# A change to a kernel

A Trainium2 kernel in Tile. Each change is traced through the code before it is run; then its result is given, and at the end why.

## The inputs

From the reference program:

~~~python
D_MODEL = 1024
BATCH = 1
SEQ = 2048
DEPTH = 1
CHUNK = 64
Q_BLOCK = 2 * CHUNK
N_META = 16
HEAD_DIM = 64
SB_HEADS = 8
SB_WIDTH = SB_HEADS * HEAD_DIM
LRU_WIDTH = D_MODEL - SB_WIDTH
LRU_BLOCKS = 8
LRU_BLOCK_DIM = LRU_WIDTH // LRU_BLOCKS
LRU_C = 8.0
LRU_CONV = 4
D_FF = 2816
FFN_CONV = 3
IN_COLS = 3 * SB_WIDTH + 2 * LRU_WIDTH
EPS = 1e-6
kernel_name = "hymba_stickbreak_rglru_convffn"
_drawn_inputs = setup_inputs
def setup_inputs(seed: int = 0) -> dict:
    key = jax.random.key(seed)
    ks = jax.random.split(key, 24)
    f32 = jnp.float32
    def nrm(k, shape, scale):
        return jax.random.normal(k, shape, f32) * scale
    a8 = jax.random.uniform(ks[12], (DEPTH, LRU_WIDTH), f32, 0.9, 0.999)
    a_base = a8 ** (1.0 / LRU_C)
    lru_lambda = jnp.log(a_base) - jnp.log1p(-a_base)
    return {
        "x": nrm(ks[0], (BATCH, SEQ, D_MODEL), 1.0),
        "meta_tokens": nrm(ks[1], (N_META, D_MODEL), 1.0),
        "norm1_g": 1.0 + nrm(ks[2], (DEPTH, D_MODEL), 0.01),
        "w_in": nrm(ks[3], (DEPTH, D_MODEL, IN_COLS), D_MODEL ** -0.5),
        "q_norm_g": 1.0 + nrm(ks[4], (DEPTH, HEAD_DIM), 0.01),
        "k_norm_g": 1.0 + nrm(ks[5], (DEPTH, HEAD_DIM), 0.01),
        "conv_w": nrm(ks[6], (DEPTH, LRU_CONV, LRU_WIDTH), LRU_CONV ** -0.5),
        "conv_b": nrm(ks[7], (DEPTH, LRU_WIDTH), 0.01),
        "w_rg_a": nrm(ks[8], (DEPTH, LRU_BLOCKS, LRU_BLOCK_DIM, LRU_BLOCK_DIM), LRU_BLOCK_DIM ** -0.5),
        "b_rg_a": nrm(ks[9], (DEPTH, LRU_WIDTH), 0.01),
        "w_rg_i": nrm(ks[10], (DEPTH, LRU_BLOCKS, LRU_BLOCK_DIM, LRU_BLOCK_DIM), LRU_BLOCK_DIM ** -0.5),
        "b_rg_i": nrm(ks[11], (DEPTH, LRU_WIDTH), 0.01),
        "lru_lambda": lru_lambda,
        "w_out": nrm(ks[13], (DEPTH, D_MODEL, D_MODEL), D_MODEL ** -0.5),
        "norm2_g": 1.0 + nrm(ks[14], (DEPTH, D_MODEL), 0.01),
        "w_ffn_in": nrm(ks[15], (DEPTH, D_MODEL, 2 * D_FF), D_MODEL ** -0.5),
        "ffn_conv_w": nrm(ks[16], (DEPTH, FFN_CONV, 2 * D_FF), FFN_CONV ** -0.5),
        "ffn_conv_b": nrm(ks[17], (DEPTH, 2 * D_FF), 0.01),
        "w_ffn_out": nrm(ks[18], (DEPTH, D_FF, D_MODEL), D_FF ** -0.5),
    }
def setup_inputs(seed=0):
    import zlib
    import numpy as np
    out = dict(_drawn_inputs(seed))
    spreads = {}
    factors = {'norm1_g': 8.0,
     'q_norm_g': 51.186,
     'k_norm_g': 45.778,
     'b_rg_a': 47.665,
     'b_rg_i': 37.288,
     'norm2_g': 41.292,
     'ffn_conv_b': 40.565,
     'conv_b': 7.113}
    for name, (base, spread) in spreads.items():
        noise = np.random.default_rng([zlib.crc32(name.encode()), seed]).standard_normal(out[name].shape)
        drawn = base * np.exp(spread * noise) if base else spread * noise
        out[name] = __import__('jax').numpy.asarray(drawn.astype(out[name].dtype))
    for name, factor in factors.items():
        out[name] = (out[name] * factor).astype(out[name].dtype)
    return out
~~~

## The kernel

This version passes the check below. Parts that the changes do not touch are left out, as marked.

~~~python
from contextlib import ExitStack
import concourse.bass as bass
import concourse.tile as tile
from concourse import mybir
from concourse._compat import with_exitstack
from concourse.masks import make_identity
F32 = mybir.dt.float32
F32R = mybir.dt.float32r
BF16 = mybir.dt.bfloat16
AF = mybir.ActivationFunctionType
ALU = mybir.AluOpType
AX = mybir.AxisListType
PSUM = bass.MemoryType.PSUM
P = 128
META = 16
SEQ = 2048
T = META + SEQ
D = 1024
KD = D // P
HEADS = 8
HD = 64
NT = SEQ // P
DFF = 2816
KF = DFF // P
EPS = 1e-6
LRU_C = 8.0
NH = 342
CW = 2 * NH
GELU_C = 0.7978845608028654
NEG = -1e30
def f(ap):
    return ap.bitcast(F32)
def chunks_of(n):
    k = -(-n // 512)
    base = (n // k) // 2 * 2
    sizes = [base] * k
    extra = (n - base * k) // 2
    for i in range(extra):
        sizes[k - 1 - i] += 2
    assert sum(sizes) == n and max(sizes) <= 512
    return sizes
@with_exitstack
def hymba_block(
    ctx: ExitStack,
    tc: tile.TileContext,
    x, meta, g1, w_in, gq, gk, conv_w, conv_b, w_a, b_a, w_i, b_i, lam,
    w_out, g2, w_f, fconv_w, fconv_b, w_fo, out,
):
# ... lines 49 to 52 left out
    def pool(stack, name, bufs=1, side=None, space=None):
        kw = {"reuse_waits": "tile"}
        if side is not None:
            kw["side"] = side
        if space is not None:
            kw["space"] = space
        return stack.enter_context(tc.tile_pool(name=name, bufs=bufs, **kw))
    dram = ctx.enter_context(tc.tile_pool(name="dram", bufs=1, space=bass.MemoryType.DRAM))
    qd = [dram.tile([2, P, T], F32, name=f"qd{j}") for j in range(4)]
    kd = [dram.tile([2, P, T], F32, name=f"kd{j}") for j in range(4)]
    vd = [dram.tile([1 + T, 2, HD], F32, name=f"vd{j}") for j in range(4)]
    od = {g: dram.tile([2, 4, P, META if g < 0 else 2 * P], F32, name=f"od{g + 1}") for g in range(-1, NT // 2)}
    old = dram.tile([4, P, T], F32, name="old")
    hres = dram.tile([SEQ, D], F32, name="hres")
    hnT = dram.tile([P, KD, 3 * CW], F32, name="hnT")
    pd = dram.tile([KF, P, SEQ], F32, name="pd")
    const = pool(ctx, "const", 1)
    ident = const.tile([P, P], F32, name="ident")
    make_identity(nc, ident)
    mhalf = const.tile([P, 4], F32, name="mhalf")
    nc.gpsimd.memset(mhalf, -0.5)
    def split_pool(h, l, src):
        nc.gpsimd.tensor_scalar(h, src, 1.0, 0.0, op0=ALU.mult, op1=ALU.add)
        nc.gpsimd.tensor_tensor(l, src, f(h), op=ALU.subtract)
    def transpose(dst, src):
        n = src.shape[0]
        nc.tensor.transpose(dst, src, ident[:n, :n])
    def mm_meta(ps, sM, mH, mL, first, last):
        if last:
            nc.tensor.matmul(ps[:META], lhsT=sM[:, 0], rhs=mL, start=False, stop=False)
        nc.tensor.matmul(ps[:3 * META], lhsT=sM.rearrange("p a t -> p (a t)"), rhs=mH, start=first, stop=last)
        if not last:
            nc.tensor.matmul(ps[:META], lhsT=sM[:, 0], rhs=mL, start=False, stop=False)
    def mm3(ps, sH, sL, mH, mL, first, last):
        nc.tensor.matmul(ps, lhsT=sH, rhs=mH, start=first, stop=False)
        nc.tensor.matmul(ps, lhsT=sH, rhs=mL, start=False, stop=False)
        nc.tensor.matmul(ps, lhsT=sL, rhs=mH, start=False, stop=last)
    heads = {}
    hb_stack = ExitStack()
    def load_head(hd, hb):
        j, hh = hd // 2, hd % 2
        rows = slice(hh * HD, hh * HD + HD)
        K2 = hb.tile([P, T], F32R, name="K2", tag="K2")
        dv = hb.tile([P, NT + 1, 2, HD], F32R, name="dv", tag="dv")
        nc.gpsimd.memset(f(dv[:, NT]), 0.0)
        cuts = [0, 4, 8, NT]
        for s0, s1 in zip(cuts, cuts[1:]):
            c0 = s0 * P + (META if s0 else 0)
            c1 = s1 * P + META
            for e in range(2):
                nc.sync.dma_start(f(K2[e * HD:(e + 1) * HD, c0:c1]), kd[j][e, rows, c0:c1])
            va = hb.tile([P, 9, HD], F32, name="va", tag="va")
            vb = hb.tile([P, 9, HD], F32, name="vb", tag="vb")
            m = s1 - s0
            for v, o in ((va, 1), (vb, 0)):
                nc.sync.dma_start(v[:, :m], vd[j][o + s0 * P:o + s1 * P, hh].rearrange("(s p) d -> p s d", p=P))
# ... lines 109 to 114 left out
        vl = hb.tile([NT + 1, HD], F32, name="vl", tag="vl")
        nc.sync.dma_start(vl[0:1], vd[j][META:META + 1, hh])
        nc.sync.dma_start(vl[1:], vd[j][META + P:1 + T:P, hh])
        vlT = hb.tile([P, NT + 1], F32, name="vlT", tag="vlT")
# ... lines 119 to 125 left out
    def acc_bank():
        return pmv.tile([P, 512], F32, name="m", tag="m", bufs=3)
    def lru_bank():
        nbank[0] += 1
        if nbank[0] % 4 == 0:
            return pmv.tile([P, 512], F32, name="v", tag="v")
        return acc_bank()
    def tu_bank():
        nbank[0] += 1
        c = "tu"[nbank[0] % 2]
        return ptu.tile([P, 512], F32, name=c, tag=c)
    a1 = pool(hb_stack, "a1", 1, side="right")
    with ExitStack() as A:
        hp = pool(A, "hnT", 1)
        hnH = hp.tile([P, KD, T], F32R, name="hnH")
        hnL = hp.tile([P, KD, T], F32R, name="hnL")
        hnM = hp.tile([P, KD, 3, META], F32R, name="hnM")
# ... lines 143 to 146 left out
        def load_cut(src, n, fast):
            st = wp.tile([P, 3, P], F32, name="wst", tag="wst", bufs=4)
            nc.sync.dma_start(st[:, :n], src)
            h = wp.tile([P, 3, P], F32R, name="wh", tag="wh", bufs=10)
            l = wp.tile([P, 3, P], F32R, name="wl", tag="wl", bufs=10)
            if fast:
                nc.gpsimd.tensor_scalar(h[:, :n], st[:, :n], 1.0, 0.0, op0=ALU.mult, op1=ALU.add)
                nc.vector.tensor_tensor(l[:, :n], st[:, :n], f(h[:, :n]), op=ALU.subtract)
            else:
                split_pool(h[:, :n], l[:, :n], st[:, :n])
            return h, l
        def load_qkv(j, fast=False):
            tiles = [load_cut(w_qkv[:, k, :, j * P:(j + 1) * P], 3, fast) for k in range(KD)]
            return [tuple(t.rearrange("p g c -> p (g c)") for t in hl) for hl in tiles]
        def load_lru(m):
            w = []
            for g in range(2):
                w.append([])
                for k0 in range(0, KD, 3):
                    n = min(3, KD - k0)
                    hl = load_cut(w_lru[:, k0:k0 + n, g, m * P:(m + 1) * P], n, True)
                    w[g] += [tuple(t[:, k] for t in hl) for k in range(n)]
            return w
        def span(i):
            return (META, 0) if i == 0 else (P, META + (i - 1) * P)
        def norm_tile(i, an, g1b):
            n, t0 = span(i)
            xt = an.tile([P, D], F32, name="xt", tag="xt")
# ... lines 175 to 177 left out
            junk = an.tile([P, D], BF16, name="junk", tag="junk", bufs=1)
            ssq = an.tile([P, 1], F32, name="ssq", tag="ssq", bufs=4)
            nc.scalar.activation(junk[:n], xt[:n], AF.Square, accum_out=ssq[:n])
            r = an.tile([P, 1], F32, name="rstd1", tag="rstd1", bufs=4)
# ... lines 182 to 195 left out
        def project(i, w, j):
            n, t0 = span(i)
            pq = (acc_bank() if j == 0 or i % 2 else tu_bank())[:, :384]
            qn = a1.tile([P, 256], F32, name="qn", tag="qn", bufs=2)
# ... lines 200 to 209 left out
            sq = a1.tile([P, 256], F32, name="sq", tag="sq")
            nc.scalar.activation(sq[:n], qk, AF.Square)
            ss = a1.tile([P, 4], F32, name="ss", tag="ss", bufs=2)
            nc.vector.tensor_reduce(ss[:n], sq[:n].rearrange("p (h d) -> p h d", d=HD), axis=AX.X, op=ALU.add)
            r = a1.tile([P, 4], F32, name="rs", tag="rs", bufs=2)
# ... lines 215 to 220 left out
            if i <= 1 or i % 4 == 1:
                vgrp["t"] = a1.tile([P, 4, 2, HD], F32, name="vt", tag="vt", bufs=2)
# ... lines 223 to 238 left out
        def turn(i, j, qn):
            n, t0 = span(i)
            if not grp:
                grp["t0"] = t0
                grp["pT"] = pmv.tile([P, 2, 256], F32, name="v", tag="v")
# ... lines 244 to 249 left out
            for s in range(2):
                hl = a1.tile([P, 2, 256], F32R, name="qk", tag="qk", bufs=2)
# ... lines 252 to 260 left out
        def qkv_run(pairs, w, before, nxt, done=None):
            late = None
            for j in pairs:
                for i in range(NT + 1):
                    before(j, i)
                    qn = project(i, w, j)
                    if late:
                        turn(*late)
                    late = (i, j, qn)
                    if i == 11:
                        if j != pairs[-1]:
                            wn = load_qkv(j + 1)
                        elif nxt is not None:
                            wn = nxt()
                        else:
                            wn = None
                w = wn
            if done:
                done()
            turn(*late)
            return w
        with ExitStack() as A1:
            an = pool(A1, "an", 2, side="right")
            g1b = an.tile([P, D], F32, name="g1b", bufs=1)
# ... lines 285 to 287 left out
            def before(j, i):
                if i == 6:
                    for c in range(4):
                        nc.sync.dma_start(vd[c][0:1].rearrange("o h (a d) -> o (h a) d", d=META), f(hnM[0:1, :, 1]))
                if i + 2 <= NT:
                    norm_tile(i + 2, an, g1b)
                else:
                    A1.close()
            gG = const.tile([P, 1], F32, name="gG")
            gqk = const.tile([P, 2], F32, name="gqk")
# ... lines 298 to 302 left out
        with ExitStack() as A2:
            a2 = pool(A2, "a2", 1, side="right")
            NCH = 344
            SEG = 2 * NCH
            NS = T // SEG
            par = a2.tile([P, 4, 8], F32, name="par")
# ... lines 309 to 313 left out
            sp = a2.tile([P, 4], F32, name="sp")
            z1 = a2.tile([P, 4], F32, name="z1")
            z2 = a2.tile([P, 4], F32, name="z2")
            mx = a2.tile([P, 4], F32, name="mx")
# ... lines 318 to 331 left out
            spn = a2.tile([P, 4], F32, name="spn")
            nc.vector.tensor_scalar(spn, sp, -LRU_C, None, op0=ALU.mult)
            nc.vector.tensor_scalar(sp, sp, 0.5 * LRU_C, None, op0=ALU.mult)
            def load_gates(m):
                row = []
                for nm, wg in (("a", w_a), ("i", w_i)):
                    bd = wp.tile([P, 3, P], F32, name="wst", tag="wst", bufs=4)[:, 0]
                    nc.gpsimd.memset(bd, 0.0)
                    nc.sync.dma_start(bd[0:HD, 0:HD], wg[0, 2 * m])
                    nc.sync.dma_start(bd[HD:P, HD:P], wg[0, 2 * m + 1])
                    h = a2.tile([P, P], F32R, name=f"gw{nm}H", tag=f"gw{nm}H", bufs=1)
                    l = a2.tile([P, P], F32R, name=f"gw{nm}L", tag=f"gw{nm}L", bufs=1)
                    split_pool(h, l, bd)
                    row.append((h, l))
                return row
            def lru_in(m, s, w, gw, halo):
                pm = par[:, m, :]
                xr = a2.tile([P, 3 + SEG], F32, name="xr", tag="xr", bufs=1)
# ... lines 350 to 360 left out
            def lru_gate(m, s, w):
                gy = a2.tile([P, SEG], F32, name="gy", tag="gy", bufs=2)
# ... lines 363 to 368 left out
                y2 = a2.tile([P, SEG], F32, name="y2", tag="y2")
# ... lines 370 to 375 left out
            def lru_conv(m, s, xr):
                pm = par[:, m, :]
                xc = a2.tile([P, SEG], F32, name="xc", tag="xc", bufs=2)
                nc.vector.tensor_scalar(xc, xr[:, 3:3 + SEG], pm[:, 3:4], pm[:, 4:5], op0=ALU.mult, op1=ALU.add)
                for c in (2, 1, 0):
                    nc.vector.scalar_tensor_tensor(xc, xr[:, c:c + SEG], pm[:, c:c + 1], xc, op0=ALU.mult, op1=ALU.add)
                xcH = a2.tile([P, SEG], F32R, name="xcH", tag="xcH")
                xcL = a2.tile([P, SEG], F32R, name="xcL", tag="xcL")
                split_pool(xcH, xcL, xc)
                halo = a2.tile([P, 3], F32, name="halo", tag="halo", bufs=2)
                nc.vector.tensor_copy(halo, xr[:, SEG:SEG + 3])
                return halo, (xc, xcH, xcL)
            def lru_rest(m, s, gw, gy, conv, prev_h):
# ... lines 389 to 391 left out
                for gi in (1, 0):
                    gt = a2.tile([P, SEG], F32, name=f"gt{gi}", tag=f"gt{gi}")
# ... lines 394 to 401 left out
                a0 = a2.tile([P, SEG], F32, name="a0", tag="y2")
                a = r
                nc.scalar.activation(a0, r, AF.Exp, scale=spn[:, m:m + 1])
                nc.scalar.activation(r, r, AF.Tanh, scale=sp[:, m:m + 1])
                nc.scalar.activation(xc, r, AF.Sqrt)
                nc.vector.scalar_tensor_tensor(r, a0, 1.0, r, op0=ALU.add, op1=ALU.mult)
                nc.vector.tensor_tensor(r, r, a0, op=ALU.add)
                nc.vector.scalar_tensor_tensor(a, r, 2.0, a0, op0=ALU.subtract, op1=ALU.mult, reverse0=True)
                nc.vector.scalar_tensor_tensor(xc, a0, 1.0, xc, op0=ALU.add, op1=ALU.mult)
                nc.gpsimd.tensor_tensor(ig, ig, xc, op=ALU.mult)
                nc.vector.tensor_tensor_scan(
                    a, a, ig, initial=0.0 if s == 0 else prev_h,
                    op0=ALU.mult, op1=ALU.add)
                end = a2.tile([P, 1], F32, name="end", tag="end", bufs=2)
                nc.vector.tensor_copy(end, a[:, SEG - 1:SEG])
# ... lines 417 to 421 left out
            for m in range(4):
                gw = load_gates(m)
                for s in range(NS):
# ... lines 425 to 430 left out
                    if s == NS - 2:
                        wn = load_lru(m + 1) if m < 3 else load_qkv(1, fast=True)
                w = wn
            prev_h = lru_rest(*late, prev_h)
        hbE = pool(hb_stack, "hbE", 1, side="right")
        hq = pool(hb_stack, "hq", 1, side="right")
        def before(j, i):
            if j == 2 and i == 0:
                heads[0] = load_head(0, hbE)
        qkv_run([1, 2, 3], w, before, None, A.close)
    fp = pool(ctx, "fw", 1)
    fw = fp.tile([P, 4, 2 * KF], F32, name="fw")
    mM = fp.tile([P, KD, 3, META], F32R, name="mM")
    nc.gpsimd.memset(f(mM), 0.0)
    mB = [fp.tile([P, KD, P], F32R, name=f"mB{a}") for a in range(2)]
    wo_stack = ExitStack()
    wop = pool(wo_stack, "wo", 1)
    woH = wop.tile([P, KD, D], F32R, name="woH")
    woL = wop.tile([P, KD, D], F32R, name="woL")
    def mix(mH, mL, src, t0, n):
        g, c0 = (-1, 0) if t0 < META else divmod(t0 - META, 2 * P)
        for a, d in enumerate((od[g][0, :, :, c0:c0 + n], od[g][1, :, :, c0:c0 + n], old[:, :, t0:t0 + n])):
            nc.sync.dma_start(src[a], d.rearrange("k p t -> p k t"))
        nc.vector.tensor_tensor(src[0], src[0], src[1], op=ALU.add)
        for ks, m in ((slice(0, 4), src[0]), (slice(4, 8), src[2])):
            nc.scalar.copy(mH[:, ks], m)
            nc.vector.tensor_tensor(mL[:, ks], m, f(mH[:, ks]), op=ALU.subtract)
    with ExitStack() as B:
        wl = pool(B, "wlow", 1)
        hbO = pool(B, "hbO", 1)
        wk = pool(B, "wk", 1)
        mask = wk.tile([P, 512], BF16, name="mask")
        nc.gpsimd.memset(mask[:, :512 - P], 0.0)
        nc.gpsimd.memset(mask[:, 512 - P:], 1.0)
        nc.gpsimd.affine_select(
            out=mask[:, 512 - P:], in_=mask[:, 512 - P:], pattern=[[1, P]], compare_op=ALU.is_ge,
            fill=0.0, base=0, channel_multiplier=-1,
        )
        G = 2
        LOW = META + 8 * P
        def load_q(head, t0, n):
            j, rows = head[:2]
            q2 = hq.tile([P, 2, G * P], F32R, name="q2", tag="q2", bufs=4)
            for e in range(2):
                nc.sync.dma_start(f(q2[e * HD:(e + 1) * HD, :, :n]), qd[j][:, rows, t0:t0 + n].rearrange("s d t -> d s t"))
            return q2
        def products_of(head, i, q2, qc):
            K2 = head[2]
            rn, t0 = (META, 0) if i < 0 else (P, META + i * P)
            n = t0 + rn
            low = n <= LOW
            kp = (wl if low else wk).tile([P, (LOW if low else T) + 112], F32, name="kp", tag="kp", bufs=4)
            if i >= 0:
                nc.gpsimd.memset(kp[:, n:n + 112], 0.0)
            sizes = chunks_of(n)
            hi = n
# ... lines 487 to 501 left out
            return kp
        def evac(h, l, src):
            nc.scalar.copy(h, src)
            nc.vector.tensor_tensor(l, src, f(h), op=ALU.subtract)
        def store_o(head, av, i0, t0, m):
            j, rows, vlT = head[0], head[1], head[4]
            ov = a1.tile([P, G * P], F32, name="qn", tag="qn", bufs=2)
            for c in range(0, m, P):
                e = min(c + P, m)
                b = i0 + 1 + c // P
                nc.scalar.activation(ov[:, c:e], av[:, c:e], AF.Identity, bias=vlT[:, b:b + 1])
            for a in range(2):
                nc.sync.dma_start(od[i0 // G][a, j, rows, :m], ov[a * HD:(a + 1) * HD, :m])
        nflush = [0]
        def flush(head, av, pend, cols, pt, nj):
            dv = head[3]
            nflush[0] += 1
            if nflush[0] % 2:
                tH = a1.tile([P, 2, 256], F32R, name="qk", tag="qk", bufs=2).rearrange("p a t -> p (a t)")
            else:
                tH = wk.tile([P, 512], F32R, name="tH", tag="tH", bufs=2)
            tL = wk.tile([P, 512], F32R, name="tL", tag="tL", bufs=4)
# ... lines 524 to 530 left out
        def outputs_of(head, g, kps):
            if g < 0:
                pt = tu_bank()
                transpose(pt[:META, :META], kps[0][:META, :META])
                av = pmv.tile([P, 2, 256], F32, name="v", tag="v")[:, 0]
                flush(head, av, [(0, 0, META, 0, META)], META, pt, 1)
                store_o(head, av, -1, 0, META)
                return
            i0 = g * G
            av = pmv.tile([P, 2, 256], F32, name="v", tag="v")[:, 0]
            nj = i0 + G + 1
            pend, cols = [], 0
            pt = tu_bank()
            for s in range(nj):
                first = max(0, s - 1 - i0)
                nn = (G - first) * P
                if cols + nn > 512:
                    flush(head, av, pend, cols, pt, nj)
                    pt = tu_bank()
                    pend, cols = [], 0
                for b in range(first, G):
                    c = cols + (b - first) * P
                    transpose(pt[:, c:c + P], kps[b][:, s * P:(s + 1) * P])
                pend.append((s, first * P, P, cols, nn))
                cols += nn
            flush(head, av, pend, cols, pt, nj)
            store_o(head, av, i0, META + i0 * P, G * P)
        def make_products(head, g):
            if g < 0:
                return [products_of(head, -1, load_q(head, 0, META), 0)]
            q2 = load_q(head, META + g * G * P, G * P)
            return [products_of(head, g * G + b, q2, b * P) for b in range(G)]
        def staging():
            return a1.tile([P, 4, 2, HD], F32, name="vt", tag="vt", bufs=2).rearrange("p a b d -> p (a b d)")
        def finish_head(head):
            vlT, vl = head[4:]
            pt = tu_bank()
            transpose(pt[:HD, :NT + 1], vl)
            nc.vector.tensor_copy(vlT[:HD], pt[:HD, :NT + 1])
        units = [(hd, g) for hd in range(HEADS) for g in (3, 7, -1, 0, 6, 1, 5, 2, 4)]
        late = []
        seen = set()
        for n, (hd, g) in enumerate(units):
            if hd not in heads:
                heads[hd] = load_head(hd, (hbE, hbO)[hd % 2])
            if hd not in seen:
                seen.add(hd)
                finish_head(heads[hd])
            if late:
                outputs_of(*late.pop(0))
            kps = make_products(heads[hd], g)
            late.append((heads[hd], g, kps))
            k = n - (len(units) - 2 * KD)
            if n == 6:
                fr = staging()[:2 * KF].rearrange("p (c m) -> p c m", c=4)
                nc.sync.dma_start(fr[:, :3], fconv_w[0].rearrange("c (m p) -> m c p", p=P))
                nc.sync.dma_start(fr[:, 3], fconv_b[0].rearrange("(m p) -> m p", p=P))
                for c in range(4):
                    pt = tu_bank()
                    transpose(pt[:, :2 * KF], fr[:, c])
                    nc.vector.tensor_copy(fw[:, c], pt[:, :2 * KF])
            if k >= 0 and k % 2 == 0:
                k //= 2
                for e in range(2):
                    es = slice(e * 512, (e + 1) * 512)
                    st = staging()
                    nc.sync.dma_start(st, w_out[k * P:(k + 1) * P, es])
                    split_pool(woH[:, k, es], woL[:, k, es], st)
        tabs = [staging(), staging(), wl.tile([P, LOW + 112], F32, name="kp", tag="kp", bufs=4)[:, :512]]
        mix(mM[:, :, 0], mM[:, :, 2], [t[:, :4 * META].rearrange("p (k t) -> p k t", k=4) for t in tabs], 0, META)
        mix(mB[0], mB[1], [t.rearrange("p (k t) -> p k t", k=4) for t in tabs], META, P)
        for l in late:
            outputs_of(*l)
    hb_stack.close()
    ps_mv.close()
    with ExitStack() as CD:
        up = pool(CD, "up", 1, side="right")
        edge = up.tile([P, 2 * KF, 2], F32, name="edge")
        with ExitStack() as C:
            C.enter_context(ps_tu)
            psu = pool(C, "psU", 2, space=PSUM)
            cp = pool(C, "cp", 2)
            mA = [cp.tile([P, KD, P], F32R, name=f"mA{a}", bufs=1) for a in range(2)]
            zero = cp.tile([P, KD, 2], F32, name="zero", bufs=1)
            nc.gpsimd.memset(zero, 0.0)
            nc.sync.dma_start(hnT[:, :, 2 + SEQ:], zero)
            def mixed(i):
                src = [cp.tile([P, 4, P], F32, name=f"m{a}", tag=f"m{a}", bufs=1) for a in range(3)]
                mix(*(mA, mB)[i % 2], src, META + (i - 1) * P, P)
            def token_tile(i, mH, mL, g2b):
                n = META if i == 0 else P
                ht = cp.tile([P, D], F32, name="ht", tag="ht", bufs=3)
                hg = cp.tile([P, D], F32, name="hg", tag="hg", bufs=1)
                nc.sync.dma_start(ht[:n], meta if i == 0 else x[(i - 1) * P:i * P, :])
                if i == 0:
                    nc.sync.dma_start(g2b, g2[0:1, :].to_broadcast([P, D]))
                for e in range(2):
                    po = psu.tile([P, 512], F32, name=f"pu{e}", tag=f"pu{e}")
                    es = slice(e * 512, (e + 1) * 512)
                    for k in range(KD):
                        if i == 0:
                            mm_meta(po, mH[:, k], woH[:, k, es], woL[:, k, es], k == 0, k == KD - 1)
                        else:
                            mm3(po, mH[:, k], mL[:, k], woH[:, k, es], woL[:, k, es], k == 0, k == KD - 1)
                    if i == 0:
                        nc.scalar.copy(hg[:n, es], po[2 * META:3 * META])
                        nc.vector.tensor_tensor(ht[:n, es], hg[:n, es], ht[:n, es], op=ALU.add)
                    nc.vector.tensor_tensor(ht[:n, es], po[:n], ht[:n, es], op=ALU.add)
                if i > 0:
                    nc.sync.dma_start(hres[(i - 1) * P:i * P, :], ht)
                ssq = cp.tile([P, 1], F32, name="ssq2", tag="ssq2", bufs=4)
                nc.scalar.activation(hg[:n], ht[:n], AF.Square, accum_out=ssq[:n])
                r = cp.tile([P, 1], F32, name="rstd2", tag="rstd2", bufs=4)
                nc.gpsimd.tensor_scalar(r[:n], ssq[:n], 1.0 / D, EPS, op0=ALU.mult, op1=ALU.add)
                nc.gpsimd.tensor_tensor(r[:n], r[:n], mhalf[:n, :1], op=ALU.pow)
                nc.vector.scalar_tensor_tensor(hg[:n], ht[:n], r[:n], g2b[:n], op0=ALU.mult, op1=ALU.mult)
                return hg
            def turn2(i, hg):
                n = META if i == 0 else P
                sT = cp.tile([P, KD, P], F32, name="sT", tag="sT", bufs=2)
                for g in range(2):
                    pt = tu_bank().rearrange("p (k t) -> p k t", t=P)
                    for kk in range(4):
                        k = 4 * g + kk
                        transpose(pt[:, kk, :n], hg[:n, k * P:(k + 1) * P])
                    dst = sT[:, 4 * g:4 * g + 4, :n]
                    if g == 0:
                        nc.scalar.copy(dst, pt[:, :, :n])
                    else:
                        nc.vector.tensor_copy(dst, pt[:, :, :n])
                if i == 0:
                    nc.sync.dma_start(hnT[:, :, 0:2], sT[:, :, META - 2:META])
                else:
                    nc.sync.dma_start(hnT[:, :, 2 + (i - 1) * P:2 + i * P], sT)
            late = None
            for i in range(NT + 1):
                if 0 < i < NT:
                    mixed(i + 1)
                if i == 0:
                    g2b = cp.tile([P, D], F32, name="g2b", bufs=1)
                hg = token_tile(i, *((mA, mB)[i % 2] if i else (mM, None)), g2b)
                if late:
                    turn2(*late)
                late = (i, hg)
            turn2(*late)
        wo_stack.close()
        with ExitStack() as Dx:
            ps = pool(Dx, "psD", 8, space=PSUM)
            dp = pool(Dx, "dp", 2)
            B11, B21, B22, T1, T2, T3, T4, B12 = range(8)
            def bank():
                return ps.tile([P, 512], F32, name="bk", tag="bk")
            def split(h, l, src, low):
                nc.scalar.copy(h, src)
                low.tensor_tensor(l, src, f(h), op=ALU.subtract)
            def build(ch):
                mats = []
                for kk in range(4):
                    bt = dp.tile([P, 8, NH], F32, name="bt", tag="bt", bufs=1)
                    for n, a, h in ((B11, 0, 0), (B12, 0, 1), (B21, 1, 0), (B22, 1, 1)):
                        c0 = ch * CW + h * NH
                        nc.sync.dma_start(bt[:, n], hnT[:, kk + 4 * a, c0:c0 + NH])
                    for o, a, b in ((T1, B12, B11), (T3, B22, B12), (T2, B22, T1), (T4, B21, T2)):
                        nc.vector.tensor_tensor(bt[:, o], bt[:, a], bt[:, b], op=ALU.subtract)
                    H = up.tile([P, 7, NH], F32R, name=f"bH{kk}", tag=f"bH{kk}")
                    L = up.tile([P, 7, NH], F32R, name=f"bL{kk}", tag=f"bL{kk}")
                    split(H, L, bt[:, :7], nc.vector)
                    mats.append((H, L))
                return mats
            def weights(jf):
                wu, wg = [dp.tile([P, KD, P], F32, name="wst", tag="wst", bufs=4) for e in range(2)]
                for e, w in ((0, wu), (1, wg)):
                    m = e * KF + jf
                    nc.sync.dma_start(w, w_f[:, m * P:(m + 1) * P].rearrange("(k p) c -> p k c", p=P))
                a11, a12, a21, a22 = wu[:, :4], wu[:, 4:], wg[:, :4], wg[:, 4:]
                ss = dp.tile([P, 3, 4, P], F32, name="ss", tag="ss", bufs=1)
                s1, s2, s4, s3 = ss[:, 0], ss[:, 1], ss[:, 2], a21
                nc.vector.tensor_tensor(s1, a21, a22, op=ALU.add)
                nc.vector.tensor_tensor(s2, s1, a11, op=ALU.subtract)
                nc.vector.tensor_tensor(s4, a12, s2, op=ALU.subtract)
                nc.vector.tensor_tensor(s3, a11, a21, op=ALU.subtract)
                out = []
                for src in (a11, s1, s2, s4, s3, a12, a22):
                    wt = dp.tile([P, 2, 4, P], F32R, name="wt", tag="wt", bufs=9)
                    split(wt[:, 0], wt[:, 1], src, nc.gpsimd)
                    out.append(wt)
                return out
            def product(ps_, wt, mats, b, first):
                for k in range(4):
                    H, L = mats[k][0][:, b], mats[k][1][:, b]
                    for n_, (s, m) in enumerate(((wt[:, 0, k], H), (wt[:, 0, k], L), (wt[:, 1, k], H))):
                        nc.tensor.matmul(
                            ps_, lhsT=s, rhs=m, start=first and k == 0 and n_ == 0, stop=k == 3 and n_ == 2,
                            skip_group_check=True)
            def ffn_in(jf, ch, mats):
                a11, s1, s2, s4, s3, a12, a22 = weights(jf)
                w = CW if ch < 2 else CW - 2
                v = 2 if ch == 0 else 0
                cu, cg = [dp.tile([P, 2 + CW], F32, name=f"c{e}", tag=f"c{e}") for e in range(2)]
                left, right = slice(2, 2 + NH), slice(2 + NH, 2 + CW)
                def snap(ps_, name):
                    t = dp.tile([P, NH], F32, name=name, tag=name)
                    nc.scalar.copy(t, ps_)
                    return t
                X, V, Y = [bank()[:, :NH] for _ in range(3)]
                product(X, a11, mats, B11, True)
                p1 = snap(X, "p1")
                product(V, s1, mats, T1, True)
                p5 = snap(V, "p5")
                product(X, s2, mats, T2, False)
                u2 = snap(X, "u2")
                product(V, s4, mats, B22, False)
                nc.vector.tensor_tensor(cu[:, right], V, u2, op=ALU.add)
                product(X, s3, mats, T3, False)
                u3 = snap(X, "u3")
                product(Y, a12, mats, B21, True)
                nc.vector.tensor_tensor(cu[:, left], Y, p1, op=ALU.add)
                product(X, a22, mats, T4, False)
                nc.scalar.copy(cg[:, left], X)
                nc.gpsimd.tensor_tensor(cg[:, right], u3, p5, op=ALU.add)
                uv = []
                for e, c_ in enumerate((cu, cg)):
                    m = e * KF + jf
                    if ch > 0:
                        nc.gpsimd.tensor_copy(c_[:, :2], edge[:, m])
                    if ch < 2:
                        nc.gpsimd.tensor_copy(edge[:, m], c_[:, CW:])
                    pf = fw[:, :, m]
                    t = dp.tile([P, CW], F32, name=f"t{e}", tag=f"t{e}")
                    nc.scalar.activation(t[:, v:w], c_[:, v + 2:w + 2], AF.Identity, bias=pf[:, 3:4], scale=pf[:, 2:3])
                    for c in (1, 0):
                        nc.vector.scalar_tensor_tensor(
                            t[:, v:w], c_[:, v + c:w + c], pf[:, c:c + 1], t[:, v:w], op0=ALU.mult, op1=ALU.add)
                    uv.append(t)
                u, g = uv
                nc.scalar.activation(g[:, v:w], g[:, v:w], AF.Silu)
                nc.vector.tensor_tensor(u[:, v:w], u[:, v:w], g[:, v:w], op=ALU.mult)
                t0 = ch * CW - 2
                nc.sync.dma_start(pd[jf][:, t0 + v:t0 + w], u[:, v:w])
            def ffn_out(q):
                acc = [[bank() for e in range(2)] for i in range(4)]
                for jf in range(KF):
                    st = dp.tile([P, KD, P], F32, name="wst", tag="wst", bufs=4).rearrange("p k c -> p (k c)")
                    nc.sync.dma_start(st, w_fo[jf * P:(jf + 1) * P, :])
                    oH, oL, pp = [dp.tile([P, 2, 4, P], F32R, name="wt", tag="wt", bufs=9) for _ in range(3)]
                    oH, oL = [t.rearrange("p a k c -> p (a k c)") for t in (oH, oL)]
                    split(oH, oL, st, nc.gpsimd)
                    pt = dp.tile([P, CW], F32, name="t0", tag="t0")[:, :512]
                    nc.sync.dma_start(pt, pd[jf][:, q * 512:(q + 1) * 512])
                    pH, pL = pp[:, 0].rearrange("p k c -> p (k c)"), pp[:, 1].rearrange("p k c -> p (k c)")
                    split(pH, pL, pt, nc.vector)
                    for i in range(4):
                        for e in range(2):
                            es, ts = slice(e * 512, (e + 1) * 512), slice(i * P, (i + 1) * P)
                            mm3(acc[i][e], pH[:, ts], pL[:, ts], oH[:, es], oL[:, es], jf == 0, jf == KF - 1)
                for i in range(4):
                    r0 = q * 512 + i * P
                    h = dp.tile([P, D], F32, name="h", tag="h")
                    nc.sync.dma_start(h, hres[r0:r0 + P, :])
                    for e in range(2):
                        es = slice(e * 512, (e + 1) * 512)
                        nc.vector.tensor_tensor(h[:, es], acc[i][e], h[:, es], op=ALU.add)
                    nc.sync.dma_start(out[r0:r0 + P, :], h)
            for ch in range(3):
                mats = build(ch)
                for jf in range(KF):
                    ffn_in(jf, ch, mats)
                for q in ((0,), (1,), (2, 3))[ch]:
                    ffn_out(q)
_INS = ["x", "meta_tokens", "norm1_g", "w_in", "q_norm_g", "k_norm_g", "conv_w", "conv_b",
        "w_rg_a", "b_rg_a", "w_rg_i", "b_rg_i", "lru_lambda", "w_out", "norm2_g",
        "w_ffn_in", "ffn_conv_w", "ffn_conv_b", "w_ffn_out"]
def kernel(**inputs):
    import numpy as _np
    import concourse.bacc as _bacc
    from concourse.bass_utils import run_bass_kernel_spmd as _run
    nc = _bacc.Bacc("TRN2", target_bir_lowering=False, num_devices=1)
    arrays, args = {}, []
    for name in _INS:
        a = _np.ascontiguousarray(inputs[name])
        arrays[f"in_{name}_dram"] = a
        args.append(nc.dram_tensor(f"in_{name}_dram", a.shape, mybir.dt.from_np(a.dtype), kind="ExternalInput").ap())
    args.append(nc.dram_tensor("out_0_dram", (1, SEQ, D), F32, kind="ExternalOutput").ap())
    with tile.TileContext(nc, schedule_with_timeline_sim=True) as tc:
        hymba_block(tc, *args)
    r = _run(nc, [arrays], core_ids=[0])
    return r.results[0]["out_0_dram"]
~~~

## The check

Each version is built for the chip and then run in the instruction-level simulator with its race detector on. The run must end, and the outputs must be finite and agree with the reference within bounds. A version can fail by a data race, a semaphore race, a deadlock, NaN or inf, wrong values, a read of memory that it has not written, or a refusal by the build. The simulator fills memory that was never written with NaN and refuses most reads of bytes that still belong to an earlier tile. Tile gives a tile its slot at its first write; tiles of one tag take their slots in the order in which the code first writes them, while other ready work may be reordered; a deadlock over slots is found when the kernel is built.

## Change 1, to the kernel above

~~~diff
--- before.py
+++ after.py
@@ -24,8 +24,9 @@
 KF = DFF // P
 EPS = 1e-6
 LRU_C = 8.0
-NH = 342
-CW = 2 * NH
+HALO = 4
+CHW = 512
+PHW = 2 * CHW
 GELU_C = 0.7978845608028654
 NEG = -1e30
 def f(ap):
@@ -64,7 +65,7 @@
     od = {g: dram.tile([2, 4, P, META if g < 0 else 2 * P], F32, name=f"od{g + 1}") for g in range(-1, NT // 2)}
     old = dram.tile([4, P, T], F32, name="old")
     hres = dram.tile([SEQ, D], F32, name="hres")
-    hnT = dram.tile([P, KD, 3 * CW], F32, name="hnT")
+    hnT = dram.tile([P, KD, T], F32, name="hnT")
     pd = dram.tile([KF, P, SEQ], F32, name="pd")
     const = pool(ctx, "const", 1)
     ident = const.tile([P, P], F32, name="ident")
@@ -603,17 +604,36 @@
             outputs_of(*l)
     hb_stack.close()
     ps_mv.close()
+    B11, B21, B22, T1, T2, T3, T4, B12 = range(8)
+    def split(h, l, src, low):
+        nc.scalar.copy(h, src)
+        low.tensor_tensor(l, src, f(h), op=ALU.subtract)
+    def half_of(ch):
+        return (META - HALO, (CHW + HALO) // 2) if ch == 0 else (META + ch * CHW, CHW // 2)
+    def build(ch, kk, mp, tmp):
+        c0, nh = half_of(ch)
+        b0, b1 = tmp()
+        bt = [t[:, c * nh:(c + 1) * nh] for t in (b0, b1) for c in range(4)]
+        for n, a, h in ((B11, 0, 0), (B12, 0, 1), (B21, 1, 0), (B22, 1, 1)):
+            nc.sync.dma_start(bt[n], hnT[:, kk + 4 * a, c0 + h * nh:c0 + (h + 1) * nh])
+        for o, a, b in ((T1, B12, B11), (T3, B22, B12), (T2, B22, T1), (T4, B21, T2)):
+            nc.vector.tensor_tensor(bt[o], bt[a], bt[b], op=ALU.subtract)
+        H = mp.tile([P, 7, (CHW + HALO) // 2], F32R, name=f"bH{ch % 2}{kk}", tag=f"bH{kk}")[:, :, :nh]
+        L = mp.tile([P, 7, (CHW + HALO) // 2], F32R, name=f"bL{ch % 2}{kk}", tag=f"bL{kk}")[:, :, :nh]
+        for d0, d1, t, m in ((0, 4, b0, 4), (4, 7, b1, 3)):
+            split(H[:, d0:d1], L[:, d0:d1], t[:, :m * nh].rearrange("p (m t) -> p m t", m=m), nc.vector)
+        return H, L
     with ExitStack() as CD:
         up = pool(CD, "up", 1, side="right")
         edge = up.tile([P, 2 * KF, 2], F32, name="edge")
+        mats = [[], []]
         with ExitStack() as C:
             C.enter_context(ps_tu)
             psu = pool(C, "psU", 2, space=PSUM)
             cp = pool(C, "cp", 2)
             mA = [cp.tile([P, KD, P], F32R, name=f"mA{a}", bufs=1) for a in range(2)]
-            zero = cp.tile([P, KD, 2], F32, name="zero", bufs=1)
-            nc.gpsimd.memset(zero, 0.0)
-            nc.sync.dma_start(hnT[:, :, 2 + SEQ:], zero)
+            def ctmp():
+                return [cp.tile([P, 2 * (CHW + HALO)], F32, name=f"bt{a}", tag=f"bt{a}", bufs=1) for a in range(2)]
             def mixed(i):
                 src = [cp.tile([P, 4, P], F32, name=f"m{a}", tag=f"m{a}", bufs=1) for a in range(3)]
                 mix(*(mA, mB)[i % 2], src, META + (i - 1) * P, P)
@@ -659,9 +679,9 @@
                     else:
                         nc.vector.tensor_copy(dst, pt[:, :, :n])
                 if i == 0:
-                    nc.sync.dma_start(hnT[:, :, 0:2], sT[:, :, META - 2:META])
+                    nc.sync.dma_start(hnT[:, :, META - HALO:META], sT[:, :, META - HALO:META])
                 else:
-                    nc.sync.dma_start(hnT[:, :, 2 + (i - 1) * P:2 + i * P], sT)
+                    nc.sync.dma_start(hnT[:, :, META + (i - 1) * P:META + i * P], sT)
             late = None
             for i in range(NT + 1):
                 if 0 < i < NT:
@@ -672,31 +692,20 @@
                 if late:
                     turn2(*late)
                 late = (i, hg)
+                if i in (8, 10, 12, 14):
+                    mats[0].append(build(0, i // 2 - 4, up, ctmp))
             turn2(*late)
         wo_stack.close()
         with ExitStack() as Dx:
+            up1 = pool(Dx, "up1", 1, side="right")
             ps = pool(Dx, "psD", 8, space=PSUM)
             dp = pool(Dx, "dp", 2)
-            B11, B21, B22, T1, T2, T3, T4, B12 = range(8)
             def bank():
                 return ps.tile([P, 512], F32, name="bk", tag="bk")
-            def split(h, l, src, low):
-                nc.scalar.copy(h, src)
-                low.tensor_tensor(l, src, f(h), op=ALU.subtract)
-            def build(ch):
-                mats = []
-                for kk in range(4):
-                    bt = dp.tile([P, 8, NH], F32, name="bt", tag="bt", bufs=1)
-                    for n, a, h in ((B11, 0, 0), (B12, 0, 1), (B21, 1, 0), (B22, 1, 1)):
-                        c0 = ch * CW + h * NH
-                        nc.sync.dma_start(bt[:, n], hnT[:, kk + 4 * a, c0:c0 + NH])
-                    for o, a, b in ((T1, B12, B11), (T3, B22, B12), (T2, B22, T1), (T4, B21, T2)):
-                        nc.vector.tensor_tensor(bt[:, o], bt[:, a], bt[:, b], op=ALU.subtract)
-                    H = up.tile([P, 7, NH], F32R, name=f"bH{kk}", tag=f"bH{kk}")
-                    L = up.tile([P, 7, NH], F32R, name=f"bL{kk}", tag=f"bL{kk}")
-                    split(H, L, bt[:, :7], nc.vector)
-                    mats.append((H, L))
-                return mats
+            def ctile(a):
+                return dp.tile([P, 2 * (CHW + HALO)], F32, name=f"c{a}", tag=f"c{a}")
+            def dtmp():
+                return [ctile(a) for a in range(2)]
             def weights(jf):
                 wu, wg = [dp.tile([P, KD, P], F32, name="wst", tag="wst", bufs=4) for e in range(2)]
                 for e, w in ((0, wu), (1, wg)):
@@ -715,58 +724,66 @@
                     split(wt[:, 0], wt[:, 1], src, nc.gpsimd)
                     out.append(wt)
                 return out
-            def product(ps_, wt, mats, b, first):
+            def product(ps_, wt, mat, b, first):
                 for k in range(4):
-                    H, L = mats[k][0][:, b], mats[k][1][:, b]
+                    H, L = mat[k][0][:, b], mat[k][1][:, b]
                     for n_, (s, m) in enumerate(((wt[:, 0, k], H), (wt[:, 0, k], L), (wt[:, 1, k], H))):
                         nc.tensor.matmul(
                             ps_, lhsT=s, rhs=m, start=first and k == 0 and n_ == 0, stop=k == 3 and n_ == 2,
                             skip_group_check=True)
-            def ffn_in(jf, ch, mats):
+            def ffn_in(jf, ph):
                 a11, s1, s2, s4, s3, a12, a22 = weights(jf)
-                w = CW if ch < 2 else CW - 2
-                v = 2 if ch == 0 else 0
-                cu, cg = [dp.tile([P, 2 + CW], F32, name=f"c{e}", tag=f"c{e}") for e in range(2)]
-                left, right = slice(2, 2 + NH), slice(2 + NH, 2 + CW)
+                cu, cg = ctile(0), ctile(1)
+                sides = []
+                for c in range(2):
+                    nh = half_of(2 * ph + c)[1]
+                    x0 = 0 if ph + c == 0 else HALO + c * CHW
+                    sides.append((nh, slice(x0, x0 + nh), slice(x0 + nh, x0 + 2 * nh)))
+                X, V, Y = [[bank()[:, :sides[c][0]] for c in range(2)] for _ in range(3)]
+                def both(ps_, wt, b, first):
+                    for c in range(2):
+                        product(ps_[c], wt, mats[c], b, first)
                 def snap(ps_, name):
-                    t = dp.tile([P, NH], F32, name=name, tag=name)
-                    nc.scalar.copy(t, ps_)
-                    return t
-                X, V, Y = [bank()[:, :NH] for _ in range(3)]
-                product(X, a11, mats, B11, True)
+                    out = []
+                    for c in range(2):
+                        t = dp.tile([P, (CHW + HALO) // 2], F32, name=f"{name}{c}", tag=f"{name}{c}", bufs=1)
+                        nc.scalar.copy(t[:, :sides[c][0]], ps_[c])
+                        out.append(t[:, :sides[c][0]])
+                    return out
+                def plus(dst, s, ps_, sb):
+                    for c in range(2):
+                        nc.vector.tensor_tensor(dst[:, sides[c][s]], ps_[c], sb[c], op=ALU.add)
+                both(X, a11, B11, True)
                 p1 = snap(X, "p1")
-                product(V, s1, mats, T1, True)
+                both(V, s1, T1, True)
                 p5 = snap(V, "p5")
-                product(X, s2, mats, T2, False)
+                both(X, s2, T2, False)
                 u2 = snap(X, "u2")
-                product(V, s4, mats, B22, False)
-                nc.vector.tensor_tensor(cu[:, right], V, u2, op=ALU.add)
-                product(X, s3, mats, T3, False)
-                u3 = snap(X, "u3")
-                product(Y, a12, mats, B21, True)
-                nc.vector.tensor_tensor(cu[:, left], Y, p1, op=ALU.add)
-                product(X, a22, mats, T4, False)
-                nc.scalar.copy(cg[:, left], X)
-                nc.gpsimd.tensor_tensor(cg[:, right], u3, p5, op=ALU.add)
-                uv = []
+                both(V, s4, B22, False)
+                plus(cu, 2, V, u2)
+                both(X, s3, T3, False)
+                plus(cg, 2, X, p5)
+                both(Y, a12, B21, True)
+                plus(cu, 1, Y, p1)
+                both(X, a22, T4, False)
+                for c in range(2):
+                    nc.scalar.copy(cg[:, sides[c][1]], X[c])
+                uv = slice(HALO - 2, HALO - 2 + PHW)
                 for e, c_ in enumerate((cu, cg)):
                     m = e * KF + jf
-                    if ch > 0:
-                        nc.gpsimd.tensor_copy(c_[:, :2], edge[:, m])
-                    if ch < 2:
-                        nc.gpsimd.tensor_copy(edge[:, m], c_[:, CW:])
+                    if ph == 0:
+                        nc.gpsimd.tensor_copy(edge[:, m], c_[:, HALO + PHW - 2:HALO + PHW])
+                    else:
+                        nc.gpsimd.tensor_copy(c_[:, HALO - 2:HALO], edge[:, m])
                     pf = fw[:, :, m]
-                    t = dp.tile([P, CW], F32, name=f"t{e}", tag=f"t{e}")
-                    nc.scalar.activation(t[:, v:w], c_[:, v + 2:w + 2], AF.Identity, bias=pf[:, 3:4], scale=pf[:, 2:3])
-                    for c in (1, 0):
-                        nc.vector.scalar_tensor_tensor(
-                            t[:, v:w], c_[:, v + c:w + c], pf[:, c:c + 1], t[:, v:w], op0=ALU.mult, op1=ALU.add)
-                    uv.append(t)
-                u, g = uv
-                nc.scalar.activation(g[:, v:w], g[:, v:w], AF.Silu)
-                nc.vector.tensor_tensor(u[:, v:w], u[:, v:w], g[:, v:w], op=ALU.mult)
-                t0 = ch * CW - 2
-                nc.sync.dma_start(pd[jf][:, t0 + v:t0 + w], u[:, v:w])
+                    t = dp.tile([P, PHW], F32, name="t", tag="t")
+                    nc.scalar.activation(t, c_[:, HALO:HALO + PHW], AF.Identity, bias=pf[:, 3:4], scale=pf[:, 2:3])
+                    nc.vector.scalar_tensor_tensor(
+                        t, c_[:, HALO - 1:HALO - 1 + PHW], pf[:, 1:2], t, op0=ALU.mult, op1=ALU.add)
+                    nc.vector.scalar_tensor_tensor(c_[:, uv], c_[:, uv], pf[:, 0:1], t, op0=ALU.mult, op1=ALU.add)
+                nc.scalar.activation(cg[:, uv], cg[:, uv], AF.Silu)
+                nc.vector.tensor_tensor(cu[:, uv], cu[:, uv], cg[:, uv], op=ALU.mult)
+                nc.sync.dma_start(pd[jf][:, ph * PHW:(ph + 1) * PHW], cu[:, uv])
             def ffn_out(q):
                 acc = [[bank() for e in range(2)] for i in range(4)]
                 for jf in range(KF):
@@ -775,7 +792,7 @@
                     oH, oL, pp = [dp.tile([P, 2, 4, P], F32R, name="wt", tag="wt", bufs=9) for _ in range(3)]
                     oH, oL = [t.rearrange("p a k c -> p (a k c)") for t in (oH, oL)]
                     split(oH, oL, st, nc.gpsimd)
-                    pt = dp.tile([P, CW], F32, name="t0", tag="t0")[:, :512]
+                    pt = dp.tile([P, PHW], F32, name="t", tag="t")[:, :512]
                     nc.sync.dma_start(pt, pd[jf][:, q * 512:(q + 1) * 512])
                     pH, pL = pp[:, 0].rearrange("p k c -> p (k c)"), pp[:, 1].rearrange("p k c -> p (k c)")
                     split(pH, pL, pt, nc.vector)
@@ -785,18 +802,20 @@
                             mm3(acc[i][e], pH[:, ts], pL[:, ts], oH[:, es], oL[:, es], jf == 0, jf == KF - 1)
                 for i in range(4):
                     r0 = q * 512 + i * P
-                    h = dp.tile([P, D], F32, name="h", tag="h")
+                    h = ctile(i % 2)[:, :D]
                     nc.sync.dma_start(h, hres[r0:r0 + P, :])
                     for e in range(2):
                         es = slice(e * 512, (e + 1) * 512)
                         nc.vector.tensor_tensor(h[:, es], acc[i][e], h[:, es], op=ALU.add)
                     nc.sync.dma_start(out[r0:r0 + P, :], h)
-            for ch in range(3):
-                mats = build(ch)
+            for ph in range(2):
+                if ph:
+                    mats[0] = [build(2, kk, up, dtmp) for kk in range(4)]
+                mats[1] = [build(2 * ph + 1, kk, up1, dtmp) for kk in range(4)]
                 for jf in range(KF):
-                    ffn_in(jf, ch, mats)
-                for q in ((0,), (1,), (2, 3))[ch]:
-                    ffn_out(q)
+                    ffn_in(jf, ph)
+                for q in range(2):
+                    ffn_out(2 * ph + q)
 _INS = ["x", "meta_tokens", "norm1_g", "w_in", "q_norm_g", "k_norm_g", "conv_w", "conv_b",
         "w_rg_a", "b_rg_a", "w_rg_i", "b_rg_i", "lru_lambda", "w_out", "norm2_g",
         "w_ffn_in", "ffn_conv_w", "ffn_conv_b", "w_ffn_out"]
~~~

### Trace

1. Diff, in order.
 - Constants: `NH`, `CW` become `HALO = 4`, `CHW = 512`, `PHW = 1024`.
 - `hnT` becomes `[P, KD, T]`, in DRAM.
 - `split` and `build` move out of `Dx`, and `half_of` is new. `build` takes a pool and a temp function, and uses tags `bH{kk}`, `bL{kk}`.
 - `C`: `zero` and its store go; `ctmp` adds tags `bt0`, `bt1`; `turn2` stores at new columns; four builds run at i = 8, 10, 12, 14.
 - `Dx`: new pool `up1`; `ctile` with tags `c0`, `c1`; `bt` and `h` tags go.
 - `ffn_in`: two chunks per weight load, six banks, single-buffered `p1`/`p5`/`u2` snaps, tag `t` of 1024 columns, in-place convolution.
 - `ffn_out`: `pt` from tag `t`, `h` from `ctile`. The outer loop has two phases.

2. Columns of `hnT`. `half_of(0)` gives (12, 258), so 12..528. `half_of(1)` gives (528, 256), so 528..1040. Chunk 2 is 1040..1552 and chunk 3 is 1552..2064 = T. Writers: i = 0 stores `hnT[:, :, META - HALO:META]`, 12..16; i = 1 stores 16..144; i = 16 stores 1936..2064. Every column read is written, and columns 0..12 are never read. The removed zero tail served the old columns 2050 and up, which have no reader now.

3. Are chunk 0's columns written before the early builds? At i = 8 `turn2(*late)` has just run for tile 7, so columns to 912 have been stored; the build needs 528. Tile records the DRAM tile dependency. Closed.

4. Temp layout. With nh = 258, four blocks fill 1032 columns, exactly `2 * (CHW + HALO)`. `B11, B21, B22, T1` are 0..3 in `b0`; `T2, T3, T4, B12` are 4..7 in `b1`. The splits cover 4 blocks of `b0` and 3 of `b1`, giving indices 0..6. T1 precedes T2 and T2 precedes T4 in the loop. Operands are SBUF on ScalarE and VectorE. Closed.

5. PSUM. Each of the six accumulators has at most 258 fp32 columns in a bank of its own, and `psD` has eight. `first` is True on each X, V and Y chunk's first product, so separate banks keep their written bits apart. `plus(cg, 2, X, p5)` reads one PSUM input and one SBUF input on VectorE, as the Trainium skill's PSUM page permits (at most one PSUM tensor input). No GpSimd instruction gets a PSUM operand.

6. Output and edges. Phase 0: c = 0 spans `cu` 0..516, c = 1 spans 516..1028. Phase 1: 4..516 and 516..1028, with columns 2..4 from `edge`. `edge` is written in phase 0 from 1026..1028 before those columns are changed: the in-place step touches 2..1026 only. Within that step column j reads and writes column j, while the tap at offset 1 has already been read into `t`. The store is 1024 columns of `pd` at `ph * PHW`. The algebra keeps u3 + p5 as X + p5. Closed.

7. Slots. `mats[0]` for ch = 2 reuses `up`'s bufs=1 tags after all of phase 0's products; `up1` for ch = 3 likewise. `dtmp` takes `c0` then `c1`, and `ffn_in` and `ffn_out` take the same tags with their last readers earlier in program order. No cycle is seen.

8. Does `Dx` fit? Two full mats sets now live together: `up` remains open and `up1` is added. Bytes per partition:
 - `up`: one matrix is 7 × 258 × 4 = 7,224; eight make 57,792; `edge` 44 × 2 × 4 = 352. Sum 58,144.
 - `up1`: 57,792.
 - `dp`: `wst` 4 × 4,096 = 16,384; `ss` 6,144; `wt` 9 × 4,096 = 36,864; `c0` and `c1` 2 × 2 × 4,128 = 16,512; `t` 2 × 4,096 = 8,192; six snaps of 1,032 = 6,192. Sum 90,288.
 - `fp`, entered on `ctx` and so still open: `fw` 704, `mM` 1,536, `mB` 2 × 4,096 = 8,192. Sum 10,432.
 - `const`: ident 512, mhalf 16, gG 4, gqk 8. Sum 540.
 Total 58,144 + 57,792 + 90,288 + 10,432 + 540 = 217,196 without padding.

9. What is the limit? The Trainium skill's SBUF page gives 224 KiB active minus 16 KiB of descriptor scratch, about 208 KiB = 212,992 bytes. The total exceeds it by 4,204 bytes.

10. Could the builder allow more than 208 KiB? The passing code's peaks are a test. Gate phase of `A`: `hnH` and `hnL` 132,096, `hnM` 1,536, `wp` 6,144 + 15,360 + 15,360, visible `a1` about 11.3 KB, visible `a2` about 30 KB, const 0.5 KB: near 212,400. After `A2`, `hbE` (about 21.9 KB) and `hq` (8,192) join `A` and `a1`: near 212,500. Both peaks sit just below 212,992, which fits that limit, though left-out lines could add tiles. Nothing printed lifts the reserve.

11. Could some counted memory be released first? `hb_stack.close()` ends `a1`, `hbE`, `hq`; `wo_stack.close()` ends `woH`, `woL`; `C` ends `cp`. None of those were counted. `fp` and `const` stay on `ctx`. `up` must stay because `mats[0]` is read in `Dx`. Within `dp` every tag is used, and bufs=2 is the pool default for `c0`, `c1` and `t`. The sum stands.

12. Comparison with the old `Dx`: mats 8 × 9,576 = 76,608, edge 352, `dp` about 111 KB, `fp` 10,432, const 540, near 199 KB. It fitted, so passing there says nothing for the new total. New `C`: `wo` 65,536, `fp` 10,432, `up` 58,144, `cp` about 43.3 KB plus 8,256, const 540, near 186 KB, which fits.

13. Weighing. The dataflow, columns, banks and slot order close. The space total in `Dx` is about 4 KiB over the usable SBUF on every schedule and would be met at build, before any simulation. The remaining doubt is the exact size of the reserve. The forecast is a refusal for lack of SBUF space when `dp` is placed beside `up` and `up1`.

Verdict before the run: the build refuses it (chance of passing: 14 in 100).

### Result

The version was refused by the build.

~~~text
ValueError: Not enough space for pool "dp" with 88.3125 kb per partition, max_allocated=0 in MemoryType.SB. There was 83.71875 kb per partition left
  Pool allocated at kernel.py:60
  line 834, in kernel: hymba_block(tc, *args)
~~~

## Trying a fix

Step 8 found the fault: with `up1` added, `dp` needs 88.3125 kb and has 83.71875, a shortage of 4,704 bytes. Step 11 keeps all of `fp`, but `mM` and `mB` (9,728 bytes) have no reader after `C`; moving them to `wo` frees them without reducing buffering.

~~~diff
--- before.py
+++ after.py
@@ -442,9 +442,9 @@
     fp = pool(ctx, "fw", 1)
     fw = fp.tile([P, 4, 2 * KF], F32, name="fw")
-    mM = fp.tile([P, KD, 3, META], F32R, name="mM")
-    nc.gpsimd.memset(f(mM), 0.0)
-    mB = [fp.tile([P, KD, P], F32R, name=f"mB{a}") for a in range(2)]
     wo_stack = ExitStack()
     wop = pool(wo_stack, "wo", 1)
+    mM = wop.tile([P, KD, 3, META], F32R, name="mM")
+    nc.gpsimd.memset(f(mM), 0.0)
+    mB = [wop.tile([P, KD, P], F32R, name=f"mB{a}") for a in range(2)]
     woH = wop.tile([P, KD, D], F32R, name="woH")
     woL = wop.tile([P, KD, D], F32R, name="woL")
~~~

`wo_stack.close()` now releases 9,728 bytes before `dp`, so 95,456 bytes are left for its 90,432. While `B` and `C` run, `fp` and `wo` together hold the same bytes as before, so their peaks do not grow. All uses of `mM` and `mB` precede the close. The remaining risk is a fault in the untested two-chunk dataflow or slot order that the refusal hid; the column and tap arithmetic gives no sign of one. Chance of passing: 86 in 100.

The patched version passed the check.

The run confirms that the patched version builds and passes; it was not run on a chip. The patch cures the fault for the check by ending the space of `mM` and `mB` before `Dx`. It keeps both matrix sets and every buffer count, and adds no ordering of its own in the code. It gives up no part of the change.

## Why change 1 failed

The rule is the builder's: a pool must fit in what the pools still open leave. A pool holds its bytes until its stack closes, whether or not its tiles are still read. The total comes from the Trainium skill's SBUF page, 224 KiB less 16 KiB of descriptor scratch. Before the change only one matrix set was open in `Dx`, so the dead tiles in `fp` did no harm.

On a chip. The build refuses this version, so no program exists and nothing reaches a chip.

The trace in hindsight. The forecast was right, by the real cause. Steps 8 and 9 decided it, and they hold: 217,196 bytes unpadded against about 208 KiB. The message gives a shortage of 4,704 where step 9 has 4,204. Of the 500 bytes more, 144 is snap padding, 196 is padding elsewhere, and about 160 are not explained by the printed lines.

Step 10 rested partly on left-out lines, and said so; the remainder that the message gives agrees with a limit near 208 KiB. Step 11 rightly kept `fp` in the sum; the patch moves three of its tiles out, `mM` and the two of `mB`. Steps 2 to 7, on dataflow and slots, were not tested by the refusal; the patched version keeps that code and passed.

To carry over. When a change keeps two generations of a large buffer alive together, sum every pool still open at that point, including tiles whose last reader has passed but whose pool sits on an outer stack. Round each tile up to 32 bytes per partition before comparing with the usable SBUF.
